# A change to a kernel

A Trainium2 kernel in raw Bass. Each change is traced through the code before it is run; then its result is given, and at the end why.

## The inputs

From the reference program:

~~~python
D_MODEL = 1024
BATCH = 1
SEQ = 256
DEPTH = 2
HEAD_DIM = 64
N_HEADS = D_MODEL // HEAD_DIM
SB_HEADS = N_HEADS // 2
NSA_HEADS = N_HEADS - SB_HEADS
NSA_KV_GROUPS = 2
FOX_HEADS = N_HEADS
CMP_LEN = 32
CMP_STRIDE = 16
SEL_LEN = 64
SEL_TOP = 16
WINDOW = 512
N_BRANCH = 3
Q_BLOCK = 128
ROPE_THETA = 500000.0
ROT_DIM = HEAD_DIM // 4
D_FF = 256 * ((8 * D_MODEL // 3 + 255) // 256)
CONV_WIDTH = 3
NORM_EPS = 1e-6
N_EVEN = (DEPTH + 1) // 2
N_ODD = DEPTH // 2
SB_W = SB_HEADS * HEAD_DIM
NSA_QW = NSA_HEADS * HEAD_DIM
NSA_KVW = NSA_KV_GROUPS * HEAD_DIM
EVEN_SPLITS = (SB_W, SB_W, SB_W, NSA_QW) + (NSA_KVW,) * 6 + (NSA_HEADS * N_BRANCH,)
EVEN_IN = sum(EVEN_SPLITS)
FOX_W = FOX_HEADS * HEAD_DIM
ODD_SPLITS = (FOX_W, FOX_W, FOX_W, FOX_HEADS)
ODD_IN = sum(ODD_SPLITS)
N_A_LAYERS = DEPTH // 2
N_B_LAYERS = DEPTH - N_A_LAYERS
D_FF_2 = 2816
A_HEADS = 8
A_KEY_DIM = 128
A_VAL_DIM = D_MODEL // A_HEADS
A_FORGET_DIM = A_HEADS * A_KEY_DIM
A_CHUNK = 64
B_GROUPS = 3
def setup_inputs(seed=0):
    out = dict(first_inputs(seed))
    for name, value in second_inputs(seed + 1).items():
        if name != "x":
            out[name + "_2"] = value
    return out
def setup_inputs(seed=0):
    import zlib
    import numpy as np
    out = dict(_drawn_inputs(seed))
    spreads = {}
    factors = {'ev_cmp_pos_k': 8.0, 'ffn_conv_b': 3.286, 'k_gain_2': 4.075, 'b_q_gain_2': 3.897}
    for name, (base, spread) in spreads.items():
        noise = np.random.default_rng([zlib.crc32(name.encode()), seed]).standard_normal(out[name].shape)
        drawn = base * np.exp(spread * noise) if base else spread * noise
        out[name] = jnp.asarray(drawn.astype(out[name].dtype))
    for name, factor in factors.items():
        out[name] = (out[name] * factor).astype(out[name].dtype)
    return out
~~~

## The kernel

This version passes the check below. Parts that the changes do not touch are left out, as marked.

~~~python
import math
from contextlib import ExitStack
import numpy as np
import concourse.bass as bass
from concourse import mybir
P = 128
T = 256
D = 1024
KT = D // P
DFF = 2816
CW = 256
NJ = DFF // CW
# ... lines 13 to 15 left out
DH = 64
N_CMP = 15
# ... lines 18 to 20 left out
U32 = mybir.dt.uint32
# ... lines 22 to 27 left out
GAIN_ROW = {"even": 0, "fox": 8, "conv0": 16, "conv1": 24, "final": 32, "kv": 40, "glu0": 48, "hgrn": 56,
            "glu1": 64, "glu2": 72, "dilated": 80, "glu3": 88}
ROW_OUT_GAIN, ROW_LB, ROW_KG, ROW_QG, VEC_ROWS = 96, 97, 113, 116, 119
CONV_ROWS = 4 * (DFF // P)
def constants():
    c = {}
    idx = np.arange(P)
# ... lines 35 to 52 left out
    c["causal"] = np.concatenate([np.zeros((P, P), np.float32), tri, tri], 1)
    st = (idx[:, None] < idx[None, :])
    one = np.ones((P, P), bool)
    keep = np.concatenate([st, one, st], 1)
    c["sb_negkeep"] = np.where(keep, -1.0, 0.0).astype(np.float32)
    c["sb_bias"] = np.where(keep, 0.0, NEG).astype(np.float32)
    c["suffix"] = (idx[:, None] >= idx[None, :]).astype(np.float32)
    tpos = (np.arange(2)[None, :, None] * P + idx[:, None, None])
# ... lines 61 to 71 stand in the diff
    sel[32 + np.arange(16), np.arange(16)] = -1.0
    c["selneg"] = sel
    c["dup16"] = (idx[None, :] == idx[:16, None] + 32 * (idx[None, :] >= 32)).astype(np.float32)
    u = np.arange(384)
    dist = 255 - u
    hot = np.zeros((32, 3, 384), np.float32)
    msk = np.zeros((16, 3, 384), np.float32)
# ... lines 79 to 101 left out
def build(nc, A, out, plan=PLAN):
    ctx = ExitStack()
    with ctx:
# ... lines 105 to 107 left out
        def sem(name):
            return ctx.enter_context(nc.semaphore(name))
# ... lines 110 to 113 left out
        xh = sb("xh", [P, KT, T], F32R)
        xl = sb("xl", [P, KT, T], F32R)
# ... lines 116 to 119 left out
        std_c, rs_c = sb("std_c", [P, 2]), sb("rs_c", [P, 2])
        vecs = sb("vecs", [P, VEC_ROWS])
        gain2 = sb("gain2", [P, KT])
        convv = sb("convv", [P, 2, CONV_ROWS])
        eps_c, one_c = sb("eps_c", [P, 1]), sb("one_c", [P, 1])
# ... lines 125 to 127 left out
        bank = [ctx.enter_context(nc.psum_tensor(f"bank{i}", [P, 512], F32)) for i in range(8)]
        arena_at = nc.sbuf_base
        arena = sb("arena", [P, ARENA])
        dk_r = nc.alloc_sbuf_tensor_at("dk_r", [P, 16, T], F32R, offset=arena_at)
        top = [0]
        def take(*shape, at=None):
            n = int(np.prod(shape))
            o = top[0] if at is None else at
            top[0] = o + n
            assert top[0] <= ARENA, top[0]
            v = arena[:, o:o + n]
            if len(shape) == 2:
                return v.rearrange("p (a b) -> p a b", a=shape[0])
            if len(shape) == 3:
                return v.rearrange("p (a b c) -> p a b c", a=shape[0], b=shape[1])
            return v
        layout = constants()[1]
        def block_consts(b):
            n = sum(w for _, w in layout[b].values())
            buf = take(n)
            return buf, {k: buf[:, o:o + w] for k, (o, w) in layout[b].items()}, sem(b + "_const_in")
        top[0] = 0
        DK, DV = take(24, T), take(2, 3 * D)
        F0 = top[0]
        vec_in = take(3, P)
        top[0] = ARENA - (8 + 6 + 1 + 1) * T
        sq, ssum, ssq, std_b = take(8, T), take(6, T), take(T), take(T)
        top[0] = F0
# ... lines 156 to 162 left out
        lo_ok = {"V": sem("lo_ok_v"), "P": sem("lo_ok_p")}
# ... lines 164 to 188 left out
        def cols(w, c0, n=CW):
            return ("cols", w, c0, n)
        W = {
            w: A[w] for w in ("ev_in", "ev_out", "od_in", "od_out", "hg_in", "hg_out", "kv", "dq", "do")
        }
        ffn_in, ffn_out = {}, {}
        for i, b in enumerate(("conv0", "conv1", "glu0", "glu1", "glu2", "glu3")):
            ffn_in[b], ffn_out[b] = A["ffn_in"][i], A["ffn_out"][i]
        streams = {
            "even": [cols("ev_in", CW * c) for c in (0, 2, 4, 8, 9, 10, 6, 7)] + [cols("ev_in", 2816, 24)]
            + [cols("ev_in", CW * c) for c in (1, 3, 5)]
# ... lines 200 to 206 stand in the diff
            + [cols("do", CW * c) for c in range(4)],
        }
        info = {}
        n_chunk = n_y = n_x = n_ff = n_st = n_xg = n_sq = 0
        def prep(block, y, after=None):
            nonlocal n_x, n_st, n_xg, n_sq
            r = {"y": y, "x0": n_x, "xg0": n_xg, "sq0": n_sq, "st": n_st, "kind": y if isinstance(y, str) else "add",
# ... lines 214 to 282 left out
        def hi_until(act, n):
            while done_hi[0] <= min(n, total_chunks - 1):
                split_hi(act, done_hi[0])
                done_hi[0] += 1
        def lo_until(dve, n):
            while done_lo[0] <= min(n, total_chunks - 1):
                if lo_by[done_lo[0]] == "V":
                    split_lo(dve, nc.vector, done_lo[0])
                done_lo[0] += 1
        def alpha(b):
            return 0.5 if b.startswith("glu") else 1.0
        before = {plan[i + 1] if i + 1 < len(plan) else "end": plan[i] for i in range(len(plan))}
# ... lines 295 to 302 left out
        class Soft:
            def __init__(self, units, ns, late, att, pt, nm, rr, copies, held=(), woven=False):
# ... lines 305 to 316 left out
                gates = sum(un.get("gate") is not None for un in units)
# ... lines 318 to 448 left out
                    rec_step(nc.vector.tensor_tensor(both[:, :, 2:4], both[:, :, 2:4], un["gate"], ALU.mult))
# ... lines 450 to 551 left out
        def pe_half(pe, n, B, mode, h, width=CW, first=None, tiles=None, acts=None, freed=False, ks=range(KT)):
# ... lines 553 to 574 left out
        def pe_chunk(pe, n, B, mode, width=CW, first=None, tiles=None, freed=False):
            for h in range(1 if mode == "fm" and width <= P else 2):
                pe_half(pe, n, B, mode, h, width, first, tiles, freed=freed)
        def pe_part_of(pe, n, B, h, ks, tiles, acts, order=tuple(range(KT))):
            if h == 0 and order[0] in ks:
                wait_split(pe, n)
                nc.tensor.matmul(B[:, :], zero16[:, :], zero16[:, :].unsqueeze(1).broadcast_to([1, 4, P]), start=True,
                                 stop=False, skip_group_check=True)
            wh, wl = slot(n, CW, hi), slot(n, CW, lo)
            e = slice(h * P, (h + 1) * P)
            for k in ks:
                tiles(k)
                last = product(B[:, h * T:(h + 1) * T], wh[:, k, e], wl[:, k, e], acts[0][:, k, :], acts[1][:, k, :],
                               False, k == order[-1], skip_group_check=True)
            if h == 1 and order[-1] in ks:
                last.then_inc(chunk_mul, 1)
        def pe_residual(pe, b, n0, tiles):
            for i in range(4):
                pe_chunk(pe, n0 + i, bank[4 + i], "fm", tiles=tiles if i == 0 else None, freed=i == 3)
        def first_xg(b):
            return info[b]["prep"]["xg0"]
        def ff_in(pe, j, par, n, F, first, it=None):
            if first is None:
                pe.wait_ge(ff_read, 2 * (F + j))
            for h in range(2):
                wait_split(pe, n + h, it)
                wh, wl = slot(n + h, of=hi), slot(n + h, of=lo)
                B = bank[2 * par + h]
# ... lines 603 to 645 left out
        def dve_ff_step(dve, b, j, par, F, first, conv, it=None):
# ... lines 647 to 698 left out
        def act_ff_step(act, b, j, par, F, first, conv, it=None):
# ... lines 700 to 709 left out
            else:
                layer, G = conv
                act.wait_ge(ff_conv, 3 * (G + j) + 3)
                for e in range(2):
                    last = nc.scalar.activation(ff_s[:, par, e, :], ff_c[:, par, e, :], ACT.Silu,
                                                bias=convv[:, layer, bass.ds(2 * j + (3 * (DFF // P) + e), 1)])
# ... lines 716 to 722 left out
        def ff_loop(eng, step, b, done, rescale=None):
# ... lines 724 to 741 left out
        def dve_prep(dve, b, scale):
# ... lines 743 to 750 left out
            for i in range(4):
                xs = x[:, 2 * i:2 * i + 2, :]
                if r["kind"] == "add":
                    kind, val = r["y"][i]
# ... lines 755 to 783 left out
            if b == FINAL:
# ... lines 785 to 787 left out
                nc.vector.tensor_tensor(fin_s[:, 4:6, :], fin_s[:, 0:2, :], fin_s[:, 2:4, :], ALU.add).then_inc(fin_dve, 1)
                dve.wait_ge(fin_dve, 2)
                nc.vector.tensor_tensor(fin_q, fin_s[:, 4, :], fin_s[:, 5, :], ALU.add).then_inc(fin_dve, 1)
            lo_until(dve, info[b]["c0"] + 3)
        def dve_rs(dve, b):
            st = info[b]["st"]
            dve.wait_ge(std_new, st)
            if b == FINAL:
                nc.vector.reciprocal(fin_rc, std_c[:, :])
                nc.vector.reciprocal(fin_rb, std_b[:, :]).then_inc(fin_dve, 1)
# ... lines 798 to 806 left out
                nc.vector.reciprocal(std_b[:, :], fin_vb).then_inc(fin_dve, 1)
                dve.wait_ge(fin_dve, 7)
                nc.vector.tensor_tensor(rs_c[:, :], std_c[:, :], fin_rc, ALU.mult)
                nc.vector.tensor_tensor(rs_b[:, :], std_b[:, :], fin_rb, ALU.mult).then_inc(rs_new, 1)
                dve.wait_ge(rs_new, st)
                return
            nc.vector.reciprocal(rs_c[:, :], std_c[:, :])
# ... lines 814 to 827 stand in the diff
            if r["kind"] == "regain" or outputs_in_xh(r):
                r["free0"] = n_free
                n_free += 3
        def act_prep(act, b):
            r = info[b]["prep"]
            if r["kind"] == "add" and r["y"][0][0] == "c":
                hi_until(act, r["y"][2][1] + 2 if b != "end" else total_chunks - 1)
# ... lines 835 to 838 left out
            by_tiles = r["kind"] == "regain" or outputs_in_xh(r)
            if info[b]["c0"] > 0 and not by_tiles:
                act.wait_ge(chunk_mul, info[b]["c0"] - 2)
            if b == plan[0]:
                hi_until(act, 0)
            for i in range(4):
                if r["kind"] != "regain":
                    act.wait_ge(x_new, r["x0"] + i + 1)
                if by_tiles:
                    act.wait_ge(*((xh_free, r["free0"] + i + 1) if i < 3 else (chunk_mul, info[b]["c0"])))
# ... lines 849 to 857 left out
            if b == FINAL:
                for t in range(KT):
                    nc.scalar.activation(fin_x2[:, t, :], x[:, t, :], ACT.Square,
                                         scale=vecs[:, GAIN_ROW["final"] + t:GAIN_ROW["final"] + t + 1]).then_inc(fin_act, 1)
# ... lines 862 to 869 left out
        def make_even():
            top[0] = 0
            top[0] = 16 * T
            out_h, out_l = dk_r[:, 0:8, :], dk_r[:, 8:16, :]
            SQ, SK, NQ = take(4, T), take(4, T), take(4, T)
# ... lines 875 to 877 left out
            KCV = take(2, T)
# ... lines 879 to 882 left out
            GT = take(2, 24)
# ... lines 884 to 902 left out
            consts, C, const_in = block_consts("even")
# ... lines 904 to 906 left out
            LK, AZ = take(4, 384), take(4, 384)
            pj_fm, pj_tm = sem("ev_fm"), sem("ev_tm")
# ... lines 909 to 923 left out
            gates = GT[:, :, :].rearrange("p t (e h b) -> p h e t b", e=2, b=3)
# ... lines 925 to 943 left out
            def sb_suffix(pe, grp):
                for i in range(4):
                    pe.wait_ge(lk_ok, 4 * grp + i + 1)
                    B, L = sb_bank(grp, i), LK[:, i, :]
# ... lines 948 to 1005 left out
            def halves(B):
                return B[:, :].rearrange("p (e t) -> p e t", e=2)
# ... lines 1008 to 1134 left out
            def out_part(pe, c, ks):
                for h in range(2):
                    if h == 0 and 0 in ks and c >= 2:
                        pe.wait_ge(*soft.at("o", c + 1))
                    pe_part_of(pe, n0 + 12 + c, bank[(3, 5, 6)[c]], h, ks, lambda k: pe.wait_ge(*of_tile(k)), (out_h, out_l),
                               tile_order)
# ... lines 1141 to 1332 left out
        def make_fox():
            top[0] = 0
            Q, KF, V = take(8, T), take(8, T), take(2, D)
# ... lines 1336 to 1378 left out
            def of_chunk(c):
                g, m = group_of(c)
                return (pj_tm, g + 1) if m == 2 else (pj_fm, 2 + 2 * g + m)
# ... lines 1382 to 1399 left out
            def out_part(c, h, ks):
                def run(pe):
                    if h == 0 and 0 in ks:
                        pe.wait_ge(*(of_chunk(12) if c == 0 else soft.at("masked", 16)))
                    pe_part_of(pe, n0 + 13 + c, bank[(3, 0, 1, 2)[c]], h, ks, lambda k: pe.wait_ge(*soft.at("o", k + 1)),
                               (out_h, out_l))
                return run
# ... lines 1407 to 1422 left out
            def pe_part(pe):
# ... lines 1424 to 1438 left out
            def dve_part(dve):
# ... lines 1440 to 1456 left out
                nc.vector.tensor_tensor(cum_r[32:48, :], bank[4][32:48, 0:T], cum_r[32:48, :].bitcast(F32),
                                        ALU.subtract).then_inc(cum_ok, 1)
                dve.wait_ge(const_in, 16)
                soft_dve(dve, soft)
            def act_part(act):
# ... lines 1462 to 1465 left out
                nc.scalar.activation(AB[0:16, :], AB[0:16, :], ACT.Exp, scale=-1.0).then_inc(f_abs, 1)
                act.wait_ge(f_abs, 2)
                nc.scalar.activation(AB[0:16, :], AB[0:16, :], ACT.Ln, bias=one_c[0:16, :]).then_inc(f_abs, 1)
                act.wait_ge(small_in, 16 * 3)
                nc.scalar.activation(sel_r[:, :], SEL_IN[:, :], ACT.Copy).then_inc(sel_ok, 1)
                act.wait_ge(rs_new, info["fox"]["st"])
# ... lines 1472 to 1474 left out
                nc.scalar.activation(cum_r[:, :], bank[4][:, 0:T], ACT.Copy).then_inc(cum_hi, 1)
                soft_act(act, soft)
            def act_ahead(act):
                act.dma_start(consts, A["consts_fox"]).then_inc(const_in, 16)
                act.dma_start(SEL_IN[:, :], A["selneg"]).then_inc(small_in, 16)
                act.dma_start(BF[0:16, :], A["b_f"]).then_inc(small_in, 16)
                act.dma_start(D16[0:16, :], A["dup16"]).then_inc(small_in, 16)
            assert top[0] <= F0
# ... lines 1483 to 1655 stand in the diff
                for c in range(4):
                    hi_until(act, n0 + c + 3)
                    act.wait_ge(pj_fm, c + 1)
# ... lines 1659 to 1716 stand in the diff
            s = {k: sem(f"{tag}_{k}") for k in ("lin", "sqr", "mean", "log", "rec", "done")}
            n0, st = info[tag]["c0"], info[tag]["st"]
            consts, C, const_in = block_c
            def mean(pe, c):
                if c == 0:
                    pe.wait_ge(const_in, 16)
                pe.wait_ge(s["sqr"], c + 1)
# ... lines 1724 to 1727 left out
            def pe_part(pe):
# ... lines 1729 to 1736 left out
            def dve_norm(dve, k):
                for k in (k, k + 1):
                    dve.wait_ge(s["rec"], k + 1)
                    d2 = dst[:, 2 * k:2 * k + 2, :]
                    nc.vector.scalar_tensor_tensor(d2, d2, gain(k // 4), tmp_r[k % 2], ALU.mult,
                                                   ALU.mult).then_inc(s["done"], 1)
            def dve_part(dve):
                rs2 = rs_b[:, :].unsqueeze(1).broadcast_to([P, 2, T])
                for c in range(12):
                    lo_until(dve, n0 + c + 2)
                    dve.wait_ge(chunk_mul, n0 + c + 1)
                    B = bank[c % 4][:, :].rearrange("p (e t) -> p e t", e=2)
# ... lines 1749 to 1764 left out
            def act_part(act):
# ... lines 1766 to 1777 left out
        def make_kv():
# ... lines 1779 to 1781 left out
            consts, C, const_in = block_consts("kv")
            n0 = info["kv"]["c0"]
            lin, sqr, mean_ok, log_ok, rec_ok, done = (sem("kv_" + k) for k in ("lin", "sqr", "mean", "log", "rec", "done"))
            small_in, rel_mm, rel_ok, v_ok = sem("kv_small_in"), sem("kv_rel_mm"), sem("kv_rel_ok"), sem("kv_v")
            def pe_part(pe):
# ... lines 1787 to 1821 left out
            def dve_part(dve):
                rs2 = rs_b[:, :].unsqueeze(1).broadcast_to([P, 2, T])
# ... lines 1824 to 1924 left out
            def take_out(dve, c, lows=True):
                if lows:
                    lo_until(dve, n0 + c + 2)
                dve.wait_ge(chunk_mul, n0 + c + 1)
                if c >= 6:
                    dve.wait_ge(*soft.at("qk", 3 * (2 * (c // 3) - 2)))
                d2, B, r2 = (turned_round(queries(c)),
                             *(v.rearrange("p e (a b) -> p e a b", a=2) for v in (
                                 bank_of(c)[:, :].rearrange("p (e t) -> p e t", e=2),
                                 rs_b[:, :].unsqueeze(1).broadcast_to([P, 2, T]))))
                nc.vector.tensor_tensor(d2, B, r2, ALU.mult).then_inc(lin, 1)
# ... lines 1936 to 1985 left out
            def out_part(c, h, ks):
                def run(pe):
                    if 0 < c and h == 0 and 0 in ks:
                        pe.wait_ge(*soft.at("masked", 48))
                    if c == 0 and h == 0 and 0 in ks:
                        pe.wait_ge(log_ok, 12)
                    pe_part_of(pe, n0 + 12 + c, bank[(3, 0, 1, 2)[c]], h, ks, lambda k: pe.wait_ge(*soft.at("o", k + 1)),
                               (out_h, out_l))
                return run
# ... lines 1995 to 2190 left out
ARENA = 25396
# ... lines 2192 to 2198 left out
    at = np.arange(2840)
# ... lines 2200 to 2204 left out
    whole = {"ev_in": ev_in, "ev_out": ev_out, "od_in": g["od_w_in"][0],
             "od_out": g["od_w_out"][0], "hg_in": g["a_w_in_2"][0], "hg_out": g["a_w_out_2"][0],
             "kv": g["w_kv_2"], "dq": g["b_w_q_2"][0], "do": g["b_w_o_2"][0]}
# ... lines 2208 to 2244 left out
~~~

## The check

Each version is built for the chip and then run in the instruction-level simulator with its race detector on. The run must end, and the outputs must be finite and agree with the reference within bounds. A version can fail by a data race, a semaphore race, a deadlock, NaN or inf, wrong values, a read of memory that it has not written, or a refusal by the build. The simulator fills memory that was never written with NaN and refuses most reads of bytes that still belong to an earlier tile. The race detector takes semaphore waits and drains, with what follows from them, as order. Queue order serves between TensorE's matmuls and transposes, except in the row-tile case below; on another engine it does not order a compute instruction's write after an earlier compute instruction's read, whatever the distance. It also counts as data races, when nothing orders them, two engines on one PSUM bank and 32-partition quadrant, reads included; two matmuls from different row tiles of one tiling mode into one bank and quadrant; and two Pool instructions in which different Q7 cores both read or both write the same 16 partitions, the cores being counted from each operand's start partition. A wait on an engine's compute instruction covers its earlier compute instructions. Most reads of SBUF or PSUM bytes last written under another tensor's name are refused, padding included.

## Change 1, to the kernel above

~~~diff
--- before.py
+++ after.py
@@ -61,11 +61,9 @@
     ok = (np.arange(N_CMP) * 16 + 31)[None, None, :] <= tpos
     c["cmp_bias"] = np.where(ok, 0.0, NEG).astype(np.float32).reshape(P, 2 * N_CMP)
     c["cmp_keep"] = ok.astype(np.float32).reshape(P, 2 * N_CMP)
-    lv = [np.eye(P, dtype=bool)]
-    for b in (64, 32, 16, 8, 4, 2, 1):
-        s, t = idx[:, None] // b, idx[None, :] // b
-        lv.append((s % 2 == 0) & (t == s + 1))
-    c["level"] = np.stack(lv, 1).astype(np.float32).reshape(P, 8 * P)
+    own, col = idx[:, None] % DH, np.arange(DH)[None, :]
+    lv = [own == col] + [(own // b % 2 == 0) & (col // b == own // b + 1) for b in (1, 2, 4, 8, 16, 32)]
+    c["level"] = np.stack(lv, 1).astype(np.float32).reshape(P, 7 * DH)
     c["block64"] = ((idx[:, None] // DH == idx[None, :] // DH) / np.float32(DH)).astype(np.float32)
     sel = np.zeros((P, 16), np.float32)
     sel[np.arange(16), np.arange(16)] = -1.0
@@ -200,7 +198,7 @@
             + [cols("ev_out", CW * c) for c in range(4)],
             "fox": [cols("od_in", 3072, 16)] + [cols("od_in", D * m + CW * g) for g in range(4) for m in range(3)]
             + [cols("od_out", CW * c) for c in range(4)],
-            "hgrn": [cols("hg_in", c0 + CW * c) for c0 in (D, 0, 3 * D, 2 * D) for c in range(4)]
+            "hgrn": [cols("hg_in", c0 + CW * c) for c0 in (D, 0, 2 * D, 3 * D) for c in range(4)]
             + [cols("hg_out", CW * c) for c in range(4)],
             "kv": [cols("kv", CW * (c // 2 + 12 * (c % 2))) for c in range(24)],
             "dilated": [cols("dq", CW * (4 * g + hg)) for hg in range(4) for g in range(3)]
@@ -814,14 +812,14 @@
             nc.vector.reciprocal(rs_b[:, :], std_b[:, :]).then_inc(rs_new, 1)
             dve.wait_ge(rs_new, st)
         def y_bank_of(b, i):
-            return bank[{"even": (3, 5, 6, 7), "fox": (3, 0, 1, 2),
+            return bank[{"even": (3, 5, 6, 7), "fox": (3, 0, 1, 2), "hgrn": (1, 0, 2, 4),
                          "dilated": (3, 0, 1, 2)}.get(info[b]["prep"]["after"], (4, 5, 6, 7))[i]]
         def dve_final(dve):
             for t in range(KT):
                 nc.vector.scalar_tensor_tensor(x[:, t, :], x[:, t, :], vecs[:, GAIN_ROW["final"] + t:GAIN_ROW["final"] + t + 1],
                                                fin_rb, ALU.mult, ALU.mult)
         def outputs_in_xh(r):
-            return r["kind"] == "add" and r["y"][0][0] == "c" and r["after"] not in ("even", "fox", "dilated")
+            return r["kind"] == "add" and r["y"][0][0] == "c" and r["after"] not in ("even", "fox", "hgrn", "dilated")
         n_free = 0
         for b in plan[1:]:
             r = info[b]["prep"]
@@ -1483,173 +1481,280 @@
             return {"pe": pe_part, "dve": dve_part, "act": act_part, "act_ahead": act_ahead}
         def make_hgrn():
             top[0] = 0
-            FP, SG, KK, Q, GG = (take(8, T) for _ in range(5))
-            LV = [take(8, T) for _ in range(2)]
-            V = take(2, D)
-            SA, SBt = take(8, T), take(8, P)
-            LB, OML = take(8), take(8)
-            OSQ, RN, OT = FP, LV[0], LV[1]
+            out_h, out_l = dk_r[:, 0:8, :], dk_r[:, 8:16, :]
+            FP, SG, KK = (take(8, T) for _ in range(3))
             consts, C, const_in = block_consts("hgrn")
             mean_e = take(P)
+            assert top[0] <= F0
+            Q, GG, QD = (take(8, T) for _ in range(3))
+            V = take(2, D)
+            W2, X2 = take(16, P), take(8, P)
+            FB = {1: SG}
+            for b in (2, 4, 8, 16, 32, 64):
+                FB[b] = take(8, T // b)
+            LB, OML = take(8), take(8)
+            assert top[0] <= ARENA - 16 * T
+            OSQ, RN, OT = take(4, T), take(4, T), take(4, T)
             mean_ok = sem("hg_mean_ok")
             pj_fm, pj_tm = sem("hg_fm"), sem("hg_tm")
             lb_d, lb_s, lb_o = sem("hg_lb_d"), sem("hg_lb_s"), sem("hg_lb_o")
-            sig, gate, lnf, silu, cum = sem("hg_sig"), sem("hg_gate"), sem("hg_ln"), sem("hg_silu"), sem("hg_cum")
-            d_k, d_q, l_e, l_k, l_q = sem("lv_dk"), sem("lv_dq"), sem("lv_exp"), sem("lv_k"), sem("lv_q")
-            l_mm, l_s = sem("lv_mm"), sem("lv_s")
-            o_h, o_l = sem("hg_o_h"), sem("hg_o_l")
+            sig, gate, silu = sem("hg_sig"), sem("hg_gate"), sem("hg_silu")
+            whole, qd, upd = sem("hg_whole"), sem("hg_qd"), sem("hg_upd")
+            l_mm, l_s, l_c = sem("lv_mm"), sem("lv_s"), sem("lv_c")
+            o_h, o_l, o_half = sem("hg_o_h"), sem("hg_o_l"), sem("hg_o_half")
             o_mm, o_sq, o_mean, o_rn, o_n, o_g = (sem("hg_o_mm"), sem("hg_o_sq"), sem("hg_o_mean"), sem("hg_o_rn"),
                                                   sem("hg_o_n"), sem("hg_o_g"))
             n0 = info["hgrn"]["c0"]
             st = info["hgrn"]["st"]
-            blocks = [128, 64, 32, 16, 8, 4, 2, 1]
-            groups = [("diag", 0, t, hh) for t in range(2) for hh in range(2)]
-            groups += [("cross", 0, 1, hh) for hh in range(2)]
-            groups += [("level", l, t, hh) for l in range(1, 8) for t in range(2) for hh in range(2)]
-            by_level = [groups[0:4], groups[4:6]] + [groups[6 + 4 * l:10 + 4 * l] for l in range(7)]
-            first_of = [0, 4] + [6 + 4 * l for l in range(7)]
-            def level_pe(pe, l):
-                if l == 0:
-                    pe.wait_ge(silu, 4)
-                    pe.wait_ge(gate, 16)
+            kinds = (0, 1, 2, 4, 8, 16, 32, 64, 128)
+            NS = len(kinds)
+            def chunk_bank(c):
+                return bank[c % 3]
+            def of_chunk(c):
+                return (pj_fm, c + 1) if c < 8 else (pj_tm, c - 7) if c < 12 else (pj_fm, c - 3)
+            def step_bank(g):
+                return bank[4 + g % 2]
+            def taken(g):
+                grp, k = divmod(g, NS)
+                return (l_s, 7 * grp + k + 1) if k < 7 else (l_c, 2 * grp + k - 6)
+            def pe_step(pe, g):
+                grp, k = divmod(g, NS)
+                b = kinds[k]
+                if g >= 2:
+                    pe.wait_ge(*taken(g - 2))
+                if k == 0:
+                    pe.wait_ge(silu, 2 * grp + 2)
+                    pe.wait_ge(gate, 8 * grp + 8)
+                elif k == 1:
+                    pe.wait_ge(qd, grp + 1)
                 else:
-                    pe.wait_ge(l_k, l)
-                    pe.wait_ge(l_q, l)
-                for i, (kind, lv, t, hh) in enumerate(by_level[l]):
-                    g = first_of[l] + i
-                    if g >= 3:
-                        pe.wait_ge(l_s, g - 2)
-                    B = bank[4 + g % 3]
-                    for k in range(4):
-                        hd = 4 * hh + k
-                        tt = slice(t * P, (t + 1) * P)
-                        if kind == "diag":
-                            lhs, rhs = KK[:, hd, tt], Q[:, hd, tt]
-                        elif kind == "cross":
-                            lhs, rhs = LV[0][:, hd, 0:P], LV[0][:, hd, P:T]
-                        else:
-                            lhs = rhs = LV[lv % 2][:, hd, tt]
-                        last = nc.tensor.matmul(B[:, k * P:(k + 1) * P], lhs, rhs, start=True, stop=True)
-                    last.then_inc(l_mm, 1)
+                    pe.wait_ge(upd, 7 * grp + k - 1)
+                B, q = step_bank(g), Q if k == 0 else QD
+                for i in range(4):
+                    hd = 4 * grp + i
+                    if b == 128:
+                        last = nc.tensor.matmul(B[:, i * P:(i + 1) * P], KK[:, hd, 0:P], q[:, hd, P:T], start=True, stop=True)
+                        continue
+                    for t in range(2):
+                        o = slice((2 * i + t) * DH, (2 * i + t + 1) * DH)
+                        if b == 64:
+                            last = nc.tensor.matmul(B[0:DH, o], KK[:, hd, t * P:t * P + DH], q[:, hd, t * P + DH:(t + 1) * P],
+                                                    start=True, stop=True)
+                            continue
+                        for j in range(2):
+                            at = slice(t * P + j * DH, t * P + (j + 1) * DH)
+                            last = nc.tensor.matmul(B[j * DH:(j + 1) * DH, o], KK[:, hd, at], q[:, hd, at], start=True,
+                                                    stop=True)
+                last.then_inc(l_mm, 1)
+            def dve_step(dve, g):
+                grp, k = divmod(g, NS)
+                b = kinds[k]
+                if k < 8:
+                    dve.wait_ge(l_mm, g + 1)
+                if k < 7:
+                    B = step_bank(g)[:, :].rearrange("p (s t) -> p s t", t=DH)
+                    dst = W2[:, 8 * grp:8 * grp + 8, 0:DH]
+                    m = C["level"][:, k * DH:(k + 1) * DH]
+                    if k == 0:
+                        ins = nc.vector.tensor_tensor(dst, B, m.unsqueeze(1).broadcast_to([P, 8, DH]), ALU.mult)
+                    else:
+                        dve.wait_ge(l_s, 7 * grp + k)
+                        ins = nc.vector.copy_predicated(dst, m.bitcast(U32).unsqueeze(1).broadcast_to([P, 8, DH]), B)
+                    ins.then_inc(l_s, 1)
+                hs = slice(4 * grp, 4 * grp + 4)
+                if 1 <= k < 7:
+                    n = 4 * T // (2 * b)
+                    kv, qv = [v[:, hs, :].rearrange("p h (n two b) -> p (h n) two b", two=2, b=b) for v in (KK, QD)]
+                    f = FB[b][:, hs, :].rearrange("p h (n two) -> p (h n) two", two=2)
+                    nc.vector.tensor_tensor(kv[:, :, 0, :], kv[:, :, 0, :], f[:, :, 1:2].broadcast_to([P, n, b]), ALU.mult)
+                    nc.vector.tensor_tensor(qv[:, :, 1, :], qv[:, :, 1, :], f[:, :, 0:1].broadcast_to([P, n, b]),
+                                            ALU.mult).then_inc(upd, 1)
+                elif k == 7:
+                    kv, qv = KK[:, hs, 0:DH], QD[:, hs, P + DH:T]
+                    nc.vector.tensor_tensor(kv, kv, FB[64][:, hs, 1:2].broadcast_to([P, 4, DH]), ALU.mult)
+                    nc.vector.tensor_tensor(qv, qv, FB[64][:, hs, 2:3].broadcast_to([P, 4, DH]), ALU.mult).then_inc(upd, 1)
+            def act_step(act, g):
+                grp, k = divmod(g, NS)
+                if k < 7:
+                    return
+                act.wait_ge(l_mm, g + 1)
+                if k == 7:
+                    nc.scalar.activation(W2[0:DH, 8 * grp:8 * grp + 8, DH:P], step_bank(g)[0:DH, :].rearrange(
+                        "p (s t) -> p s t", t=DH), ACT.Copy).then_inc(l_c, 1)
+                else:
+                    nc.scalar.activation(X2[:, 4 * grp:4 * grp + 4, :], step_bank(g)[:, :].rearrange(
+                        "p (h t) -> p h t", t=P), ACT.Copy).then_inc(l_c, 1)
+            def out_bank(p):
+                return bank[6 + p % 2]
+            def pe_values(pe, grp):
+                pe.wait_ge(pj_tm, 2 * grp + 2)
+                pe.wait_ge(l_c, 2 * grp + 2)
+                if grp:
+                    pe.wait_ge(o_n, 2)
+                def rows(p, r, start):
+                    for e in range(2):
+                        hd = 2 * p + e
+                        for t in range(2):
+                            o = out_bank(p)[:, e * T + t * P + r:e * T + (t + 1) * P]
+                            last = nc.tensor.matmul(o, V[r:r + DH, t, hd * P:(hd + 1) * P],
+                                                    W2[r:r + DH, 2 * hd + t, 0:P - r], start=start and e == 0 and t == 0,
+                                                    stop=not start and e == 1, skip_group_check=True)
+                    last.then_inc(o_half if start else o_mm, 1)
+                def across(p):
+                    for e in range(2):
+                        hd = 2 * p + e
+                        nc.tensor.matmul(out_bank(p)[:, e * T + P:(e + 1) * T], V[:, 0, hd * P:(hd + 1) * P],
+                                         X2[:, hd, :], start=False, stop=False, skip_group_check=True)
+                p = 2 * grp
+                rows(p, 0, True)
+                rows(p + 1, DH, True)
+                across(p)
+                across(p + 1)
+                pe.wait_ge(o_half, 2 * grp + 2)
+                rows(p, DH, False)
+                rows(p + 1, 0, False)
+            mean_bank = (3, 3, 3, 5)
+            def pe_mean(pe, p):
+                pe.wait_ge(o_sq, p + 1)
+                pe.wait_ge(mean_ok, 1)
+                if p in (1, 2):
+                    pe.wait_ge(o_rn, p)
+                nc.tensor.matmul(bank[mean_bank[p]][:, :], mean_e[:, :], OSQ[:, 2 * (p % 2):2 * (p % 2) + 2, :], start=True,
+                                 stop=True).then_inc(o_mean, 1)
+            def act_square(act, p):
+                act.wait_ge(o_mm, p + 1)
+                nc.scalar.activation(OSQ[:, 2 * (p % 2):2 * (p % 2) + 2, :], halves(out_bank(p)), ACT.Square).then_inc(o_sq, 1)
+            def act_root(act, p):
+                act.wait_ge(o_mean, p + 1)
+                nc.scalar.activation(RN[:, 2 * (p % 2):2 * (p % 2) + 2, :], halves(bank[mean_bank[p]]), ACT.Sqrt,
+                                     bias=eps_c[:, :]).then_inc(o_rn, 1)
+            def dve_norm(dve, p):
+                two = slice(2 * (p % 2), 2 * (p % 2) + 2)
+                dve.wait_ge(o_rn, p + 1)
+                nc.vector.reciprocal(RN[:, two, :], RN[:, two, :]).then_inc(o_n, 1)
+                dve.wait_ge(o_n, 2 * p + 1)
+                nc.vector.scalar_tensor_tensor(OT[:, two, :], halves(out_bank(p)), vecs[:, ROW_OUT_GAIN:ROW_OUT_GAIN + 1],
+                                               RN[:, two, :], ALU.mult, ALU.mult).then_inc(o_n, 1)
+            def dve_gate(dve, p):
+                two = slice(2 * (p % 2), 2 * (p % 2) + 2)
+                dve.wait_ge(silu, 5 + p)
+                dve.wait_ge(o_n, 2 * p + 2)
+                nc.vector.tensor_tensor(OT[:, two, :], OT[:, two, :], GG[:, 2 * p:2 * p + 2, :], ALU.mult).then_inc(o_g, 1)
+            def act_high(act, p):
+                act.wait_ge(o_g, p + 1)
+                nc.scalar.activation(out_h[:, 2 * p:2 * p + 2, :], OT[:, 2 * (p % 2):2 * (p % 2) + 2, :],
+                                     ACT.Copy).then_inc(o_h, 1)
+            def dve_low(dve, p):
+                dve.wait_ge(o_h, p + 1)
+                two = slice(2 * p, 2 * p + 2)
+                nc.vector.tensor_tensor(out_l[:, two, :], OT[:, 2 * (p % 2):2 * (p % 2) + 2, :], out_h[:, two, :].bitcast(F32),
+                                        ALU.subtract).then_inc(o_l, 1)
+            def halves(B):
+                return B[:, :].rearrange("p (e t) -> p e t", e=2)
+            def out_part(pe, c, ks):
+                for h in range(2):
+                    if h == 0 and 0 in ks:
+                        pe.wait_ge(*of_chunk((13, 15, 14)[c]))
+                    pe_part_of(pe, n0 + 16 + c, bank[(1, 0, 2)[c]], h, ks, lambda k: pe.wait_ge(o_l, k // 2 + 1),
+                               (out_h, out_l))
             def pe_part(pe):
-                done = 0
-                for c in range(16):
+                for c in range(6):
                     if c == 2:
                         pe_stats(pe, "hgrn")
-                    if c >= 4:
-                        pe.wait_ge(pj_fm, min(c - 3, 12))
-                    pe_chunk(pe, n0 + c, bank[c % 4], "tm" if c >= 12 else "fm",
-                             first=first_xg("hgrn") if c == 0 else None)
-                    if c >= 9 and done < 9:
-                        level_pe(pe, done)
-                        done += 1
-                for l in range(done, 9):
-                    level_pe(pe, l)
-                pe.wait_ge(pj_tm, 4)
-                pe.wait_ge(l_s, len(groups))
-                pe.wait_ge(mean_ok, 1)
-                for p in range(4):
-                    for e in range(2):
-                        hd = 2 * p + e
-                        o = bank[p][:, e * T:(e + 1) * T]
-                        nc.tensor.matmul(o, V[:, 0, hd * P:(hd + 1) * P], SA[:, hd, :], start=True, stop=False)
-                        last = nc.tensor.matmul(o[:, P:T], V[:, 1, hd * P:(hd + 1) * P], SBt[:, hd, :], start=False,
-                                                stop=True)
-                    last.then_inc(o_mm, 1)
-                for p in range(4):
-                    pe.wait_ge(o_sq, p + 1)
-                    nc.tensor.matmul(bank[4 + p][:, :], mean_e[:, :], OSQ[:, 2 * p:2 * p + 2, :], start=True,
-                                     stop=True).then_inc(o_mean, 1)
-                pe_residual(pe, "hgrn", n0 + 16, lambda k: pe.wait_ge(o_l, k // 2 + 1))
+                    if c >= 3:
+                        pe.wait_ge(*of_chunk(c - 3))
+                    pe_chunk(pe, n0 + c, chunk_bank(c), "fm", first=first_xg("hgrn") if c == 0 else None)
+                for i in range(20):
+                    c, h = 6 + i // 2, i % 2
+                    if h == 0:
+                        pe.wait_ge(*of_chunk(c - 3))
+                    pe_half(pe, n0 + c, chunk_bank(c), "tm" if 8 <= c < 12 else "fm", h)
+                    if i == 9:
+                        pe_values(pe, 0)
+                    if i < 2 * NS:
+                        pe_step(pe, i)
+                    if i in (11, 12):
+                        pe_mean(pe, i - 11)
+                    if i == 18:
+                        pe_values(pe, 1)
+                for p in (2, 3):
+                    pe_mean(pe, p)
+                for c in range(3):
+                    out_part(pe, c, range(4))
+                for k in (4, 6):
+                    for c in range(3):
+                        out_part(pe, c, (k, k + 1))
+                for h in range(2):
+                    pe_half(pe, n0 + 19, bank[4], "fm", h, acts=(out_h, out_l))
             def dve_part(dve):
                 rs2 = rs_b[:, :].unsqueeze(1).broadcast_to([P, 2, T])
                 nc.vector.memset(mean_e[:, :], 1.0 / P).then_inc(mean_ok, 1)
                 def evac(c):
-                    lo_until(dve, n0 + c + 2)
                     dve.wait_ge(chunk_mul, n0 + c + 1)
-                    B = bank[c % 4][:, :].rearrange("p (e t) -> p e t", e=2)
-                    dst = (FP, Q, GG)[c // 4][:, 2 * (c % 4):2 * (c % 4) + 2, :]
-                    nc.vector.tensor_tensor(dst, B, rs2, ALU.mult).then_inc(pj_fm, 1)
+                    dst = {0: FP, 1: Q, 3: GG}[c // 4][:, 2 * (c % 4):2 * (c % 4) + 2, :]
+                    nc.vector.tensor_tensor(dst, halves(chunk_bank(c)), rs2, ALU.mult).then_inc(pj_fm, 1)
+                def gates(c):
+                    for hd in (2 * c, 2 * c + 1):
+                        dve.wait_ge(sig, 2 * c + 2)
+                        nc.vector.tensor_scalar(SG[:, hd, :], SG[:, hd, :], OML[:, hd:hd + 1], LB[:, hd:hd + 1], ALU.mult,
+                                                ALU.add).then_inc(gate, 1)
+                        nc.vector.tensor_scalar(KK[:, hd, :], KK[:, hd, :], OML[:, hd:hd + 1], None,
+                                                ALU.mult).then_inc(gate, 1)
+                def decayed(grp):
+                    dve.wait_ge(silu, 2 * grp + 2)
+                    hs = slice(4 * grp, 4 * grp + 4)
+                    nc.vector.tensor_tensor(QD[:, hs, :], Q[:, hs, :], SG[:, hs, :], ALU.mult).then_inc(qd, 1)
                 nc.vector.tensor_tensor(LB[:, :], vecs[:, ROW_LB:ROW_LB + 8], vecs[:, ROW_LB + 8:ROW_LB + 16],
                                         ALU.subtract).then_inc(lb_d, 1)
                 dve.wait_ge(lb_s, 1)
                 nc.vector.tensor_scalar(OML[:, :], LB[:, :], -1.0, 1.0, ALU.mult, ALU.add).then_inc(lb_o, 1)
                 dve.wait_ge(lb_o, 1)
+                lo_until(dve, n0 + 2)
                 for c in range(4):
                     evac(c)
-                for hd in range(8):
-                    dve.wait_ge(sig, 2 * (hd // 2) + 2)
-                    nc.vector.tensor_scalar(SG[:, hd, :], SG[:, hd, :], OML[:, hd:hd + 1], LB[:, hd:hd + 1], ALU.mult,
-                                            ALU.add).then_inc(gate, 1)
-                    nc.vector.tensor_scalar(KK[:, hd, :], KK[:, hd, :], OML[:, hd:hd + 1], None,
-                                            ALU.mult).then_inc(gate, 1)
-                for c in range(4, 8):
-                    evac(c)
-                dve.wait_ge(lnf, 1)
-                for hd in range(8):
-                    nc.vector.tensor_tensor_scan(FP[:, hd, :], one_c[:, :].broadcast_to([P, T]), SG[:, hd, :], 0.0, ALU.mult,
-                                                 ALU.add).then_inc(cum, 1)
-                dve.wait_ge(cum, 8)
-                evac(8)
-                def diff(l):
-                    b, buf = blocks[l], LV[l % 2]
-                    if l >= 2:
-                        dve.wait_ge(l_mm, first_of[l])
-                    cv = FP[:, :, :].rearrange("p h (n two b) -> p (h n) two b", two=2, b=b)
-                    lv = buf[:, :, :].rearrange("p h (n two b) -> p (h n) two b", two=2, b=b)
-                    ref = cv[:, :, 1, 0:1].broadcast_to([P, 8 * T // (2 * b), b])
-                    nc.vector.tensor_tensor(lv[:, :, 0, :], ref, cv[:, :, 0, :], ALU.subtract).then_inc(d_k, 1)
-                def keys(l):
-                    b, buf = blocks[l], LV[l % 2]
-                    dve.wait_ge(l_e, l + 1)
-                    kv = KK[:, :, :].rearrange("p h (n two b) -> p (h n) two b", two=2, b=b)
-                    lv = buf[:, :, :].rearrange("p h (n two b) -> p (h n) two b", two=2, b=b)
-                    nc.vector.tensor_tensor(lv[:, :, 0, :], lv[:, :, 0, :], kv[:, :, 0, :], ALU.mult).then_inc(l_k, 1)
-                def take_out(l):
-                    for i, (kind, lv, t, hh) in enumerate(by_level[l]):
-                        g = first_of[l] + i
-                        dve.wait_ge(l_mm, g + 1)
-                        B = bank[4 + g % 3][:, :].rearrange("p (h t) -> p h t", h=4)
-                        hs = slice(4 * hh, 4 * hh + 4)
-                        dst = SBt[:, hs, :] if t and kind != "cross" else SA[:, hs, 0:P]
-                        m = C["level"][:, lv * P:(lv + 1) * P]
-                        if kind == "diag":
-                            ins = nc.vector.tensor_tensor(dst, B, m.unsqueeze(1).broadcast_to([P, 4, P]), ALU.mult)
-                        elif kind == "cross":
-                            ins = nc.vector.tensor_copy(SA[:, hs, P:T], B)
-                        else:
-                            ins = nc.vector.copy_predicated(dst, m.bitcast(U32).unsqueeze(1).broadcast_to([P, 4, P]), B)
-                        ins.then_inc(l_s, 1)
-                more = [9, 10, 11]
+                    lo_until(dve, n0 + c + 3)
+                    if c >= 1:
+                        gates(c - 1)
+                evac(4)
+                gates(3)
+                lo_until(dve, n0 + 7)
+                dve.wait_ge(gate, 16)
+                for m, b in enumerate((2, 4, 8, 16, 32, 64)):
+                    f = FB[b // 2][:, :, :].rearrange("p h (n two) -> p (h n) two", two=2)
+                    if m >= 1:
+                        dve.wait_ge(whole, m)
+                    nc.vector.tensor_tensor(FB[b][:, :, :].rearrange("p h n -> p (h n)"), f[:, :, 0], f[:, :, 1],
+                                            ALU.mult).then_inc(whole, 1)
+                evac(5)
+                decayed(0)
+                dve.wait_ge(whole, 6)
                 dve.wait_ge(const_in, 16)
-                diff(0)
-                for l in range(8):
-                    keys(l)
-                    if more:
-                        evac(more.pop(0))
-                    lo_until(dve, n0 + l + 11)
-                    take_out(l)
-                    if l + 1 < 8:
-                        diff(l + 1)
-                take_out(8)
-                def outputs_low(p):
-                    dve.wait_ge(o_h, p + 1)
-                    two = slice(2 * p, 2 * p + 2)
-                    nc.vector.tensor_tensor(xl[:, two, :], OT[:, two, :], xh[:, two, :].bitcast(F32),
-                                            ALU.subtract).then_inc(o_l, 1)
-                for p in range(4):
-                    dve.wait_ge(o_rn, 5 + p)
-                    dst = OT[:, 2 * p:2 * p + 2, :]
-                    nc.vector.scalar_tensor_tensor(dst, bank[p][:, :].rearrange("p (e t) -> p e t", e=2),
-                                                   vecs[:, ROW_OUT_GAIN:ROW_OUT_GAIN + 1], RN[:, 2 * p:2 * p + 2, :],
-                                                   ALU.mult, ALU.mult).then_inc(o_n, 1)
-                    dve.wait_ge(o_n, p + 1)
-                    nc.vector.tensor_tensor(dst, dst, GG[:, 2 * p:2 * p + 2, :], ALU.mult).then_inc(o_g, 1)
-                    if p >= 1:
-                        outputs_low(p - 1)
-                outputs_low(3)
+                for i in range(20):
+                    c, h = 6 + i // 2, i % 2
+                    if i < 2 * NS:
+                        dve_step(dve, i)
+                    if i == 4:
+                        decayed(1)
+                    if h == 0:
+                        lo_until(dve, n0 + c + 2)
+                    elif c < 8 or c >= 12:
+                        evac(c)
+                    if i in (13, 14):
+                        dve_norm(dve, i - 13)
+                    if i in (15, 17):
+                        dve_gate(dve, (i - 15) // 2)
+                    if i in (16, 18):
+                        dve_low(dve, (i - 16) // 2)
+                lo_until(dve, n0 + 18)
+                dve_norm(dve, 2)
+                dve_gate(dve, 2)
+                dve_norm(dve, 3)
+                dve_low(dve, 2)
+                dve_gate(dve, 3)
+                dve_low(dve, 3)
+            def act_ahead(act):
+                act.dma_start(consts, A["consts_hgrn"]).then_inc(const_in, 16)
             def act_part(act):
-                act.dma_start(consts, A["consts_hgrn"]).then_inc(const_in, 16)
                 hi_until(act, n0 + 2)
                 act.wait_ge(lb_d, 1)
                 nc.scalar.activation(LB[:, :], LB[:, :], ACT.Sigmoid).then_inc(lb_s, 1)
@@ -1659,58 +1764,47 @@
                     two = slice(2 * c, 2 * c + 2)
                     nc.scalar.activation(SG[:, two, :], FP[:, two, :], ACT.Sigmoid).then_inc(sig, 1)
                     nc.scalar.activation(KK[:, two, :], FP[:, two, :], ACT.Sigmoid, scale=-1.0).then_inc(sig, 1)
-                act.wait_ge(gate, 15)
-                nc.scalar.activation(SG[:, :, :], SG[:, :, :], ACT.Ln).then_inc(lnf, 1)
-                for c in range(4):
-                    hi_until(act, n0 + c + 7)
-                    act.wait_ge(pj_fm, 5 + c)
-                    nc.scalar.activation(Q[:, 2 * c:2 * c + 2, :], Q[:, 2 * c:2 * c + 2, :], ACT.Silu).then_inc(silu, 1)
+                def silu_of(c):
+                    dst, n = (Q, c + 1) if c < 8 else (GG, c - 3)
+                    act.wait_ge(pj_fm, n)
+                    two = slice(2 * (c % 4), 2 * (c % 4) + 2)
+                    nc.scalar.activation(dst[:, two, :], dst[:, two, :], ACT.Silu).then_inc(silu, 1)
                 act.wait_ge(rs_new, st)
+                hi_until(act, n0 + 7)
+                silu_of(4)
+                silu_of(5)
                 def v_out(c):
                     act.wait_ge(chunk_mul, n0 + c + 1)
                     for t in range(2):
-                        last = nc.scalar.activation(V[:, t, (c - 12) * CW:(c - 11) * CW],
-                                                    bank[c % 4][:, t * CW:(t + 1) * CW], ACT.Copy, scale=rs_c[:, t:t + 1])
+                        last = nc.scalar.activation(V[:, t, (c - 8) * CW:(c - 7) * CW],
+                                                    chunk_bank(c)[:, t * CW:(t + 1) * CW], ACT.Copy, scale=rs_c[:, t:t + 1])
                     last.then_inc(pj_tm, 1)
-                for l in range(8):
-                    hi_until(act, n0 + l + 11)
-                    act.wait_ge(d_k, l + 1)
-                    act.wait_ge(d_q, l + 1)
-                    nc.scalar.activation(LV[l % 2][:, :, :], LV[l % 2][:, :, :], ACT.Exp).then_inc(l_e, 1)
-                    if 4 <= l:
-                        v_out(12 + l - 4)
-                act.wait_ge(pj_fm, 12)
-                nc.scalar.activation(GG[:, :, :], GG[:, :, :], ACT.Silu).then_inc(silu, 1)
-                for p in range(4):
-                    act.wait_ge(o_mm, p + 1)
-                    nc.scalar.activation(OSQ[:, 2 * p:2 * p + 2, :], bank[p][:, :].rearrange("p (e t) -> p e t", e=2),
-                                         ACT.Square).then_inc(o_sq, 1)
-                for p in range(4):
-                    act.wait_ge(o_mean, p + 1)
-                    nc.scalar.activation(RN[:, 2 * p:2 * p + 2, :], bank[4 + p][:, :].rearrange("p (e t) -> p e t", e=2),
-                                         ACT.Ln, bias=eps_c[:, :]).then_inc(o_rn, 1)
-                for p in range(4):
-                    act.wait_ge(o_rn, p + 1)
-                    nc.scalar.activation(RN[:, 2 * p:2 * p + 2, :], RN[:, 2 * p:2 * p + 2, :], ACT.Exp,
-                                         scale=-0.5).then_inc(o_rn, 1)
-                for p in range(4):
-                    act.wait_ge(o_g, p + 1)
-                    nc.scalar.activation(xh[:, 2 * p:2 * p + 2, :], OT[:, 2 * p:2 * p + 2, :], ACT.Copy).then_inc(o_h, 1)
-            def pool_part(pool):
-                for l in range(8):
-                    b, buf = blocks[l], LV[l % 2]
-                    cv = FP[:, :, :].rearrange("p h (n two b) -> p (h n) two b", two=2, b=b)
-                    lv = buf[:, :, :].rearrange("p h (n two b) -> p (h n) two b", two=2, b=b)
-                    qv = Q[:, :, :].rearrange("p h (n two b) -> p (h n) two b", two=2, b=b)
-                    ref = cv[:, :, 1, 0:1].broadcast_to([P, 8 * T // (2 * b), b])
-                    pool.wait_ge(cum, 8)
-                    if l >= 2:
-                        pool.wait_ge(l_mm, first_of[l])
-                    nc.gpsimd.tensor_tensor(lv[:, :, 1, :], cv[:, :, 1, :], ref, ALU.subtract).then_inc(d_q, 1)
-                    pool.wait_ge(silu, 4)
-                    pool.wait_ge(l_e, l + 1)
-                    nc.gpsimd.tensor_tensor(lv[:, :, 1, :], lv[:, :, 1, :], qv[:, :, 1, :], ALU.mult).then_inc(l_q, 1)
-            return {"pe": pe_part, "dve": dve_part, "act": act_part, "pool": pool_part}
+                for i in range(20):
+                    c, h = 6 + i // 2, i % 2
+                    if h == 0:
+                        hi_until(act, n0 + c + 2)
+                    elif 8 <= c < 12:
+                        v_out(c)
+                    else:
+                        silu_of(c)
+                    if i < 2 * NS:
+                        act_step(act, i)
+                    if i == 10:
+                        act_square(act, 0)
+                        act_square(act, 1)
+                    if i in (11, 12):
+                        act_root(act, i - 11)
+                    if i in (15, 17):
+                        act_high(act, (i - 15) // 2)
+                    if i == 18:
+                        act_square(act, 2)
+                        act_square(act, 3)
+                act_root(act, 2)
+                act_root(act, 3)
+                hi_until(act, n0 + 18)
+                act_high(act, 2)
+                act_high(act, 3)
+            return {"pe": pe_part, "dve": dve_part, "act": act_part, "act_ahead": act_ahead}
         def turned_round(v):
             return v.rearrange("p e (a b) -> p e a b", a=2)[:, :, :, ::-1]
         def make_head_norm(tag, dst, gain, tmp_sq, tmp_r, block_c, reverse=False):
~~~

### Trace

1. Hunks in order.
- `level`: 8×128 columns become 7×64, for kinds diag, 1, 2, 4, 8, 16, 32.
- `hgrn` stream: V becomes chunks 8–11 and GG chunks 12–15.
- `y_bank_of`: after hgrn, banks (1, 0, 2, 4). `outputs_in_xh` now excludes hgrn.
- `make_hgrn`: new arena layout, `out_h/out_l` in `dk_r`, chunk banks 0–2, step banks 4/5, output banks 6/7, mean banks (3,3,3,5), new semaphores `whole, qd, upd, l_c, o_half`, consts DMA moved to `act_ahead`, Pool part removed.

2. Space, in floats per partition.
- FP 0–2048, SG 2048–4096, KK 4096–6144.
- F0 = 24·256 + 6144 = 12288. The consts start at 6144 and fit with `mean_e` if under about 6000; their width is left out. Call the top after `mean_e` X; with only `level` (448), X = 6720.
- Then Q, GG, QD 6144, V 2048, W2 2048, X2 1024, FB 8·(128+64+32+16+8+4) = 2016, LB/OML 16. The sum is 13296, giving 20016 against ARENA − 4096 = 21300.
- OSQ, RN, OT add 3072, giving 23088 < 25396. They overlap `sq` (21300–23348), dead after the statistics. `std_b` at 25140 is untouched.

3. Aliasing: `out_h` = `dk_r[:, 0:8]` lies on FP, and `out_l` on SG (= FB[1]). Is a still-needed byte overwritten?
- `act_high(0)` at i=15 writes heads 0–1 of FP, whose last readers are ACT's own sigmoids. It waits `o_g`, which is DVE work following `sig` waits. Ordered.
- `dve_low(0)` at i=16 writes SG heads 0–1, and `dve_low(1)` at i=18 heads 2–3. DVE read these in `decayed(0)`, in the FB[2] product and in step g=1. It waits `o_h`, which follows `o_g`, a later DVE instruction that covers them.
- SG heads 4–7 are last read at g=10 and written after the loop, again through `o_h`.
- Under the `dk_r` name PE reads tile k only after `o_l >= k//2+1`. No read meets another name's bytes.

4. Steps, with NS = 9.
- PE g=2 waits `taken(0)` = l_s 1 and `upd` 1 (7·0+2−1). DVE k=1..7 gives seven `upd` per group, so g=8 waits upd 7, g=11 waits 8, and g=17 waits 14. The counts match.
- `taken(7)` = l_c 1, `taken(8)` = l_c 2 and `taken(9)` = l_s 8, all matching.
- The in-place KK/QD updates at step k follow `l_mm >= g+1`, which follows PE's wait on the previous `upd`. Both the write-after-read and the same-engine read-after-write are closed.
- `decayed(0)` waits `silu` 2, after `gate` 16. `decayed(1)` waits silu 4.
- All these matmuls have K=128. The j=0/1 pairs are column tiles writing different quadrants.

5. Is there a cycle in the loop?
- `decayed(1)` at DVE i=4 needs `silu_of(7)` (ACT i=3), which needs `evac(7)` (DVE i=3), which needs PE chunk 7 (i=3).
- `dve_step(i)` needs PE step i, which is issued after PE's half at i. PE at i=2 (c=7) waits `of_chunk(4)`, already done.
- `pe_values(0)` at i=9 needs `pj_tm` 2 (`v_out(9)`, ACT i=7) and `l_c` 2 (ACT i=8).
- `pe_mean(0)` at i=11 needs `o_sq` 1 (ACT i=10). Before that, ACT i=9 `v_out(10)` needs chunk 10, finished at PE i=9.
- ACT i=11 runs `v_out(11)` then `act_root(0)`. `pe_mean(1)` at i=12 waits `o_rn` 1.
- `dve_gate(0)` at i=15 needs silu 5, from chunk 12 (ACT i=13, `evac(12)` at DVE i=13). `dve_gate(1)` at i=17 needs silu 6 (ACT i=15).
- ACT i=17 `silu_of(14)` needs `evac(14)` at DVE i=17, which precedes `dve_gate(1)`; `act_high(1)` then follows.
- ACT i=18 `act_square(2)` needs `pe_values(1)`. ACT i=19 needs `evac(15)`, which needs PE i=19. No cycle appears.
- The bodies of `split_lo`, `split_hi` and `pe_half` are left out.

6. `pe_values`: row tiles and accumulation bits.
- `rows(p,0,True)` writes bank 6 and `rows(p+1,64,True)` writes bank 7, so the two row tiles use different banks. The wait `o_half >= 2grp+2` precedes the swapped pair.
- The first matmul has M=128, so `start` clears all four quadrants. Columns not yet written are overwritten by the first later write and then added to. The Trainium skill, "PSUM — Partial Sum Buffer", states this idiom for disjoint columns.
- With r=0, `W2[0:64, ., 0:128]` is read, its right half written by `act_step` k=7. With r=64 only columns 0:64 are read. `W2[64:128, ., 64:128]` is never written and never read.
- W2's DVE writes: does PE know l_s 7? `pe_step(8)` waited `taken(6)` = l_s 7. For group 1, `pe_step(17)` waited `taken(15)` = l_s 14. Covered.

7. Output bank reuse: `if grp: pe.wait_ge(o_n, 2)`.
- `dve_norm(p)` increments `o_n` twice: the reciprocal gives 2p+1, and the `scalar_tensor_tensor` reading `out_bank(p)` gives 2p+2. So `o_n >= 2` frees bank 6 only. Bank 7 is read by `dve_norm(1)` at DVE i=14, the instruction that makes o_n 4.
- `pe_values(1)` writes bank 7 in `rows(3, DH, True)`. Does another PE wait cover DVE's i=14 read?
- DVE at i=14 issues `dve_step(14)`, then `lo_until`, then `dve_norm(1)`. At i=15 it issues `dve_step(15)` (k=6), whose `copy_predicated` gives l_s 14 and whose update gives upd 13.
- PE `pe_step(16)` (k=7) waits `upd >= 7+7−1 = 13`, and `pe_step(17)` waits l_s 14 and upd 14. Both come before i=18.
- A wait on an engine's compute instruction covers its earlier compute instructions, so `dve_norm(1)` is covered. The weak-looking count is closed.
- ACT's Square reads of banks 6/7 precede `o_sq`, and Square against DVE on one bank is ordered through `o_mean` and `o_rn`.

8. Mean banks and scratch buffers.
- Bank 3, p=0: the lines that read what its earlier user, `ff_in` of the previous block, wrote there are left out. p=1 and p=2 wait `o_rn`.
- Bank 5, p=3: step 17 wrote it and `act_step(17)` read it (l_c 4), which `pe_values(1)` waited for.
- OSQ: `act_square(2)` waits `o_mm` 3, a PE instruction later than means 0 and 1.
- RN: `act_root(2)` waits `o_mean` 3, and PE by then knows DVE through i=16.
- OT slot 0: `dve_norm(2)` overwrites what `act_high(0)` (o_h 1, waited) and `dve_low(0)` read, the latter on the same engine at i=16. It waits `o_rn` 3 ← `o_mean` 3 ← PE. PE waited `of_chunk` at i=18 for c−3 = 12 only, and upd 14 comes from `dve_step(16)`, issued before `dve_low(0)`.
- On the ACT side, `act_high(1)` at i=17 waited `o_g` 2 (DVE i=17) and `silu_of(15)` waited `evac(15)` (DVE i=19). Both precede `act_root(2)`, so `dve_low(0)` and `dve_low(1)` (i=18) are covered for both slots.

9. Output projection banks.
- c=0 uses bank 1, last holding chunk 13 (13%3=1). c=1 uses bank 0 (chunk 15) and c=2 uses bank 2 (chunk 14). `of_chunk((13,15,14))` matches.
- Bank 4 was last read by `act_step(16)` (l_c 3), covered. The order (1,0,2,4) equals `y_bank_of`.
- Bank 4's earliest step use follows the chunk-0 wait on the prepared input.

10. Values.
- The decay from s to t is the product of f over (s, t]. QD starts with f[t] and KK with 1, which is right for level 1.
- After level b, the first-half keys take the second half's product and the second-half queries take the first half's product.
- At k=7, keys 0:64 take `FB[64][1]` and queries 192:256 take `FB[64][2]`, completing b=128.
- Sqrt plus reciprocal replaces Ln/Exp equivalently. `copy_predicated` keeps an SBUF mask with a PSUM source.

11. Weighing. No fault is certain on the printed lines. The riskiest new access is `rows(3, DH, True)` into bank 7 behind `o_n >= 2`, closed by `pe.wait_ge(upd, 7 * grp + k - 1)` in steps 16 and 17. The remaining risk lies in the left-out weight-slot pacing, the bank 3 history and the treatment of `across` beside the row tiles. The version is expected to pass.

Verdict before the run: it passes the check (chance of passing: 72 in 100).

### Result

The version passed the check. It also gave the right result on a Trainium2 chip.

## Why change 1 passed

A near version failed with a data race:

~~~text
PsumBankConflict: PSUM bank conflict (core 0): PE WRITE(bank6) and the earlier PE WRITE(bank6) both use PSUM bank 6, partitions 0-31, and nothing orders them: the earlier instruction is PE instruction #7398 and engine PE is only synchronized with PE instructions through #7370. PSUM collision: two Tensor Engine matmuls from different row tiles (stationary operands at SBUF partitions 0 and 64, tiling mode 64x128) write the same PSUM bank quadrant (partitions 0-127 and 0-127) without ordering. The PE array runs different row tiles of one tiling mode concurrently; on trn2 this is NRT error 1004 (PSUM_COLLISION) at 4 or more fp32 columns per matmul and silently wrong sums at 1-2 columns.
[cut]
~~~

From that version to this one:

~~~diff
--- before.py
+++ after.py
@@ -1502,5 +1502,5 @@
             whole, qd, upd = sem("hg_whole"), sem("hg_qd"), sem("hg_upd")
             l_mm, l_s, l_c = sem("lv_mm"), sem("lv_s"), sem("lv_c")
-            o_h, o_l = sem("hg_o_h"), sem("hg_o_l")
+            o_h, o_l, o_half = sem("hg_o_h"), sem("hg_o_l"), sem("hg_o_half")
             o_mm, o_sq, o_mean, o_rn, o_n, o_g = (sem("hg_o_mm"), sem("hg_o_sq"), sem("hg_o_mean"), sem("hg_o_rn"),
                                                   sem("hg_o_n"), sem("hg_o_g"))
@@ -1600,6 +1600,5 @@
                                                     W2[r:r + DH, 2 * hd + t, 0:P - r], start=start and e == 0 and t == 0,
                                                     stop=not start and e == 1, skip_group_check=True)
-                    if not start:
-                        last.then_inc(o_mm, 1)
+                    last.then_inc(o_half if start else o_mm, 1)
                 def across(p):
                     for e in range(2):
@@ -1612,4 +1611,5 @@
                 across(p)
                 across(p + 1)
+                pe.wait_ge(o_half, 2 * grp + 2)
                 rows(p, DH, False)
                 rows(p + 1, 0, False)
~~~

The most fragile place is `pe_values`. Each output bank is written by matmuls from two row tiles: `V[r:r + DH, ...]` at r = 0 and r = 64. Bank 6 takes `rows(p, 0, True)` and later `rows(p, DH, False)`; bank 7 takes them in the opposite order. The Trainium skill, "PSUM — Partial Sum Buffer", states that different row tiles cannot write one bank at the same time and that software must synchronize them. The check follows that rule, so PE queue order does not serve here.

Two lines keep it right. `last.then_inc(o_half if start else o_mm, 1)` puts the increment on the last matmul of each starting pass, two per group. `pe.wait_ge(o_half, 2 * grp + 2)` waits for 2 in group 0 and 4 in group 1, so both starting passes complete before the swapped pair issues.

The near version lacked both lines. Its message names two PE writes to bank 6 with stationary operands at partitions 0 and 64, tiling mode 64x128, with PE synchronized only through #7370 against #7398. The pair is likely `rows(p, 0, True)` and `rows(p, DH, False)`; the `across` matmuls between them gave no order. Message and skill page agree on error 1004. The near version on a chip: not run.

The trace in hindsight. Step 6 decided it by noting that `o_half >= 2grp+2` precedes the swapped row-tile pair, though step 11 ranked the bank 7 reuse behind `o_n >= 2` as riskier than this row-tile pair. Steps 2 (consts width), 5 (`split_lo`, `split_hi`, `pe_half`), 8 (earlier users of bank 3) and 9 (first step use of bank 4) rested on left-out lines. The pass settles these for the checker, along with the doubt about `across` beside the row tiles: it raised no conflict. The chip run gave the right result.

To carry over. When a change splits a contraction into matmuls of one tiling mode whose operands start at partitions 0 and 64 and both accumulate into one PSUM bank and quadrant, check for a PE wait that covers the first tile's last matmul, or an explicit drain, before the other tile writes. To the check, matmuls issued in between are not order by themselves.
